# A change to a kernel

A Trainium2 kernel in Tile. Each change is traced through the code before it is run; then its result is given, and at the end why.

## The inputs

From the reference program:

~~~python
D_MODEL = 2048
BATCH = 1
SEQ = 256
DEPTH = 2
GRID_W = 64
MIX_WIDTH = D_MODEL
HALF = MIX_WIDTH // 2
HEAD_DIM = 128
NA_HEADS = HALF // HEAD_DIM
NA_WIN_ROWS_MAX = 8
NA_WIN_COLS = 16
HG_HEADS = HALF // HEAD_DIM
HG_EXPAND = 128
HG_FDIM = HG_HEADS * HG_EXPAND
HG_VDIM = HALF // HG_HEADS
HG_CHUNK = 64
POOL_WINDOWS = (2, 4, 8, 16)
POOL_GROUPS = len(POOL_WINDOWS)
POOL_GROUP_DIM = HALF // POOL_GROUPS
GQA_Q_HEADS = HALF // HEAD_DIM
GQA_KV_HEADS = 2
KV_W = GQA_KV_HEADS * HEAD_DIM
Q_BLOCK = 128
ROPE_THETA = 10000.0
FFN_HIDDEN = -(-8 * D_MODEL // (3 * 256)) * 256
AB_IN = 3 * HALF + 2 * HG_FDIM + HG_FDIM + 2 * HALF
CD_IN = HALF + HALF + 2 * KV_W
N_AB = (DEPTH + 1) // 2
N_CD = DEPTH // 2
DN_ALPHA = (2 * DEPTH) ** 0.25
DN_BETA = (8 * DEPTH) ** -0.25
LN_EPS = 1e-5
RMS_EPS = 1e-6
kernel_name = "hybrid_natten_hgrn2_pool_gqa_encoder"
_drawn_inputs = setup_inputs
def setup_inputs(seed: int = 0) -> dict:
    key = jax.random.key(seed)
    ks = jax.random.split(key, 19)
    n = jax.random.normal
    f32 = jnp.float32
    return {
        "x": n(ks[0], (BATCH, SEQ, D_MODEL), f32),
        "ab_w_in": n(ks[1], (N_AB, D_MODEL, AB_IN), f32) * D_MODEL ** -0.5,
        "ab_w_out": n(ks[2], (N_AB, MIX_WIDTH, D_MODEL), f32) * (MIX_WIDTH ** -0.5 * DN_BETA),
        "na_rpb": 0.1 * n(ks[3], (N_AB, NA_HEADS, 2 * NA_WIN_ROWS_MAX - 1, 2 * NA_WIN_COLS - 1), f32),
        "hg_lb_logits": 0.5 * n(ks[4], (N_AB, HG_FDIM), f32),
        "hg_norm_w": 1.0 + 0.1 * n(ks[5], (N_AB, HALF), f32),
        "cd_w_in": n(ks[6], (N_CD, D_MODEL, CD_IN), f32) * D_MODEL ** -0.5,
        "cd_w_out": n(ks[7], (N_CD, MIX_WIDTH, D_MODEL), f32) * (MIX_WIDTH ** -0.5 * DN_BETA),
        "pool_w": n(ks[8], (N_CD, POOL_GROUPS, POOL_GROUP_DIM, POOL_GROUP_DIM), f32) * POOL_GROUP_DIM ** -0.5,
        "pool_scale": 1.0 + 0.1 * n(ks[9], (N_CD, HALF), f32),
        "d_q_norm": 1.0 + 0.1 * n(ks[10], (N_CD, HEAD_DIM), f32),
        "d_k_norm": 1.0 + 0.1 * n(ks[11], (N_CD, HEAD_DIM), f32),
        "ln_mix_g": 1.0 + 0.1 * n(ks[12], (DEPTH, D_MODEL), f32),
        "ln_mix_b": 0.02 * n(ks[13], (DEPTH, D_MODEL), f32),
        "ffn_w_gate": n(ks[14], (DEPTH, D_MODEL, FFN_HIDDEN), f32) * D_MODEL ** -0.5,
        "ffn_w_up": n(ks[15], (DEPTH, D_MODEL, FFN_HIDDEN), f32) * D_MODEL ** -0.5,
        "ffn_w_down": n(ks[16], (DEPTH, FFN_HIDDEN, D_MODEL), f32) * (FFN_HIDDEN ** -0.5 * DN_BETA),
        "ln_ffn_g": 1.0 + 0.1 * n(ks[17], (DEPTH, D_MODEL), f32),
        "ln_ffn_b": 0.02 * n(ks[18], (DEPTH, D_MODEL), f32),
    }
def setup_inputs(seed=0):
    import zlib
    import numpy as np
    out = dict(_drawn_inputs(seed))
    spreads = {}
    factors = {'na_rpb': 8.0, 'hg_norm_w': 3.546, 'd_q_norm': 8.0, 'd_k_norm': 8.0, 'pool_scale': 2.727}
    for name, (base, spread) in spreads.items():
        noise = np.random.default_rng([zlib.crc32(name.encode()), seed]).standard_normal(out[name].shape)
        drawn = base * np.exp(spread * noise) if base else spread * noise
        out[name] = __import__('jax').numpy.asarray(drawn.astype(out[name].dtype))
    for name, factor in factors.items():
        out[name] = (out[name] * factor).astype(out[name].dtype)
    return out
~~~

## The kernel

This version passes the check below. Parts that the changes do not touch are left out, as marked.

~~~python
import math
from contextlib import ExitStack
import numpy as np
import concourse.bass as bass
import concourse.tile as tile
from concourse import mybir
from concourse._compat import with_exitstack
from concourse.masks import make_identity
F32 = mybir.dt.float32
F32R = mybir.dt.float32r
I32 = mybir.dt.int32
AF = mybir.ActivationFunctionType
ALU = mybir.AluOpType
PSUM = bass.MemoryType.PSUM
P = 128
T = 256
NT = T // P
D = 2048
KT = D // P
NCH = 512
HEADS = 8
# ... lines 22 to 28 left out
ALPHA = 4.0 ** 0.25
# ... lines 30 to 33 left out
A_Q, A_K, A_V, H_Q, H_FF, H_FB, H_I, H_G = (8 * i for i in range(8))
def ab_plan():
    def chunk(kind, i):
        if kind in ("g", "v"):
            return [(H_G if kind == "g" else A_V) + 4 * i + a for a in range(4)]
        first, second = {"hgz": (H_FF, H_FB), "hgq": (H_Q, H_I), "qk": (A_Q, A_K)}[kind]
        return [first + 2 * i, first + 2 * i + 1, second + 2 * i, second + 2 * i + 1]
    return [((kind, i), chunk(kind, i)) for kind, i in AB_ORDER]
def cd_plan():
    return [
        ("kv", list(range(16, 20))),
        (("q", 0), list(range(8, 12))),
        (("q", 1), list(range(12, 16))),
        (("c", 0), list(range(0, 4))),
        (("c", 1), list(range(4, 8))),
    ]
AB_ORDER = (('hgz', 0), ('hgq', 0), ('hgz', 1), ('hgq', 1), ('g', 0), ('v', 0), ('qk', 0), ('qk', 1), ('hgz', 2), ('hgq', 2), ('hgz', 3), ('hgq', 3), ('v', 1), ('qk', 2), ('qk', 3), ('g', 1))
AB_OUT_GROUPS = (2, 0, 1, 3)
CD_OUT_GROUPS = (2, 0, 3, 1)
FIRST_STEP = 5
HELD = 6
# ... lines 55 to 63 stand in the diff
    mult, add, sub = ALU.mult, ALU.add, ALU.subtract
    cp = ctx.enter_context(tc.tile_pool(name="cp", bufs=1))
    wp = ctx.enter_context(tc.tile_pool(name="wp", bufs=1))
    ap_ = ctx.enter_context(tc.tile_pool(name="acts", bufs=1))
    sm = ctx.enter_context(tc.tile_pool(name="sm", bufs=4))
    banks = {}
    def open_banks(kind):
        if banks:
            banks["stack"].close()
        stack = ctx.enter_context(ExitStack())
        pool = stack.enter_context(tc.tile_pool(name="ps", bufs=1, space=PSUM, reuse_waits="tile"))
        banks.update(stack=stack, pool=pool, kind=kind)
    def bank(tag, bufs):
        return banks["pool"].tile([P, NCH], F32, tag=tag, name=tag, bufs=bufs)
    open_banks("uses")
    mhalf = cp.tile([P, 32], F32, name="mhalf")[:, :8]
    nc.gpsimd.memset(mhalf, -0.5)
    ident = cp.tile([P, P], F32, name="ident")
    make_identity(nc, ident)
    def acc():
        return bank("acc", 3 if banks["kind"] == "uses" else 4)
    def trp():
        return bank("tr", 2) if banks["kind"] == "uses" else bank("un", 4)
    def mxp():
        return bank("mx", 3)
    def transpose(o, src, eye):
        return nc.tensor.transpose(o, src, eye)
    def split(hi, lo, src):
        nc.scalar.copy(hi, src)
        return nc.vector.tensor_tensor(lo, src, hi.bitcast(F32), op=sub).ins
    pending = []
    rings = [(wp, 4)]
    turn = [0]
    def open_ring(pool, bufs):
        rings.append((pool, bufs))
        turn[0] = -12
# ... lines 100 to 106 stand in the diff
        held[0] -= 1
        slots = [r for r in rings for _ in range(r[1])]
        pool, bufs = rings[0] if turn[0] < 0 else slots[turn[0] * 3 % len(slots) if len(slots) % 3 else turn[0] % len(slots)]
        turn[0] += 1
        with tc.high_priority(offset=400):
            raw = wp.tile([P, 2, NCH], F32, tag="raw", name="raw", bufs=4)
            hi = pool.tile([P, 2, NCH], F32R, tag="whi", name="whi", bufs=bufs)
            lo = pool.tile([P, 2, NCH], F32R, tag="wlo", name="wlo", bufs=bufs)
            parts = 1 + len(between)
            n = 2 // parts
            for i in range(parts):
                if i:
                    between[i - 1]()
                s = slice(i * n, (i + 1) * n)
                load = nc.sync.dma_start(raw[:, s, :], src[:, s, :])
                if first[0]:
                    tc.keep_in_program_order(load)
                last_load[0] = load.ins
# ... lines 125 to 141 stand in the diff
        def step():
            if next(pending[0], None) is None:
                pending.pop()
        def mms(i, tok, pin=False, kks=(0, 1)):
            hi, lo = loaded[i]
            for kk in kks:
                xh, xl = lhs(tok, halves[i][1][kk])
                to = halves[i][2] if len(halves[i]) > 2 else 0
                same = [j for j in range(n) if len(halves[j]) < 3 or halves[j][2] == to]
                first = i == same[0] and kk == 0
                last = i == same[-1] and kk == 1
                o = outs[tok][to] if len(halves[i]) > 2 else outs[tok]
                mm3(o, (xh, xl), (hi[:, kk, :], lo[:, kk, :]), first and not seeded, last, pin, skip_group_check=seeded)
        if tok_major:
            for i, half in enumerate(halves):
                src = half[0]
                if pending and i >= FREE:
                    held[0] = 1
                loaded.append(load_half(src))
            for tok in range(NT):
                for i in range(n):
                    if pending and i >= FIRST_STEP:
                        step()
                    mms(i, tok, True)
                    if pending and tok == 0:
                        held[0] = HELD
                while pending:
                    step()
                if after:
                    after(tok)
        else:
            for i, half in enumerate(halves):
                src = half[0]
                loaded.append(load_half(src, before(i) if before else ()))
# ... lines 176 to 182 stand in the diff
    def rstd_of(var, n, scale=None, eps=LN_EPS):
        r = sm.tile([P, 8], F32, tag="rstd", name="rstd", bufs=6)
        if scale is None:
            nc.vector.tensor_scalar(r[:, :n], var, eps, None, op0=add)
        else:
            nc.vector.tensor_scalar(r[:, :n], var, scale, eps, op0=mult, op1=add)
        nc.gpsimd.tensor_tensor(r[:, :n], r[:, :n], mhalf[:, :n], op=ALU.pow)
        return r
    def new_xT():
        xh = [ap_.tile([P, KT, P], F32R, tag=f"xTh{t}", name=f"xTh{t}") for t in range(NT)]
        xl = [ap_.tile([P, KT, P], F32R, tag=f"xTl{t}", name=f"xTl{t}") for t in range(NT)]
        return xh, xl
    def new_yT():
        yh = ap_.tile([P, 4, T], F32R, tag="yTh", name="yTh", bufs=3)
        yl = ap_.tile([P, 4, T], F32R, tag="yTl", name="yTl", bufs=3)
        return yh, yl
    def fourth():
        return tuple(ap_.tile([P, 4, T], F32R, tag=n, name=n, bufs=1) for n in ("y4h", "y4l"))
    def x_lhs(xT):
        return lambda tok, k: (xT[0][tok][:, k, :], xT[1][tok][:, k, :])
    def y_lhs(groups):
        def f(tok, k):
            g = groups[k // 4]
            s = slice(tok * P, (tok + 1) * P)
            return g[0][:, k % 4, s], g[1][:, k % 4, s]
        return f
    def transpose4(src, hi, lo, ahead_by=0):
        t = trp()
        for k in range(4):
            transpose(t[:, k * P : (k + 1) * P], src[:, k * P : (k + 1) * P], ident)
        v = t.rearrange("p (k t) -> p k t", k=4)
        with tc.high_priority(offset=ahead_by):
            return split(hi, lo, v)
    def split_tile(pool, shape, src, tag, bufs=1):
        hi = pool.tile(shape, F32R, tag=tag + "h", name=tag + "h", bufs=bufs)
        lo = pool.tile(shape, F32R, tag=tag + "l", name=tag + "l", bufs=bufs)
        if src is not None:
            split(hi, lo, src)
        return hi, lo
    def mm3(o, lhs, rhs, start, stop, pin=False, **more):
        for n, (a, b) in enumerate(((1, 0), (0, 0), (0, 1))):
            ins = nc.tensor.matmul(o, lhs[a], rhs[b], start=start and n == 0, stop=stop and n == 2, **more)
            if pin:
                tc.keep_in_program_order(ins)
    def at(pair, *ix):
        return pair[0][ix], pair[1][ix]
    def new_stats():
        return [sm.tile([P, 4, 6], F32, tag=f"st{t}", name=f"st{t}", bufs=1) for t in range(NT)]
    def residual_tools(res, gam, bet, stats):
# ... lines 232 to 234 left out
        def evac(tok, n, psum, seeded, keep=False):
# ... lines 236 to 243 left out
        def norm(tok, xT=None, out_rows=None, late={}):
# ... lines 245 to 250 left out
            def centre(j):
                r, g, _ = cols(j)
                return nc.vector.scalar_tensor_tensor(r, late.get(j, r), mv[:, 0:1], g, op0=sub, op1=mult)
            def scale(j):
                r, _, b = cols(j)
# ... lines 256 to 258 left out
            if out_rows is None:
                for j in range(4):
                    centre(j)
                for j in range(4):
                    r, _, b = cols(j)
# ... lines 264 to 267 left out
            else:
                for j in (3, 0, 1):
                    tc.keep_in_program_order(centre(j))
                r, _, b = cols(3)
# ... lines 272 to 279 left out
        def flip(tok, xT):
            for j in range(4):
                s = slice(j * NCH, (j + 1) * NCH)
                r = res[tok][:, s]
                with tc.high_priority(offset=1000):
                    t = mxp() if j % 2 else trp()
                    for k in range(4):
                        tc.keep_in_program_order(transpose(t[:, k * P : (k + 1) * P], r[:, k * P : (k + 1) * P], ident))
                    hi, lo = (x[tok][:, 4 * j : 4 * j + 4, :] for x in xT)
                    v = t.rearrange("p (k t) -> p k t", k=4)
                    act = nc.scalar.copy(hi, v)
                    dve = nc.vector.tensor_tensor(lo, v, hi.bitcast(F32), op=sub)
                if j == 3:
                    ahead[:] = [dve.ins, act.ins]
                yield j
        return seed, evac, norm
    def load_gb(pool, i, which):
        g = pool.tile([P, D], F32, tag="gam", name="gam", bufs=1)
        b = pool.tile([P, D], F32, tag="bet", name="bet", bufs=1)
        nc.sync.dma_start(g, a[f"ln_{which}_g"][i : i + 1, :].to_broadcast([P, D]))
        nc.sync.dma_start(b, a[f"ln_{which}_b"][i : i + 1, :].to_broadcast([P, D]))
        return g, b
    def out_proj(w, order, groups, res, gb):
        seed, evac, norm = residual_tools(res, *gb, new_stats())
        lhs = y_lhs(groups)
        xT = new_xT()
        for n in range(4):
            outs = [acc() for _ in range(NT)]
            for tok in range(NT):
                if n == 3:
                    seed(tok, n, outs[tok], ALPHA)
            halves = [(w[n, 2 * g + i], two(4 * g + 2 * i)) for g in order for i in range(2)]
            def after(tok):
                with tc.high_priority(offset=1000 if n == 3 else 0):
                    evac(tok, n, outs[tok], n == 3, n == 3)
                    if n == 3:
# ... lines 316 to 496 stand in the diff
        open_ring(keep(f"er{layer}"), 4)
        open_ring(later_pool(stack, f"e{layer}"), 3)
        turn[0] = 0
        fp = later_pool(stack, f"g{layer}")
# ... lines 501 to 507 stand in the diff
            for j in range(2):
                evac(tok, j, outs[tok][j], True)
        outs = [[acc(), None] for _ in range(NT)]
        for tok in range(NT):
            outs[tok][1] = mxp()
        for j in range(2):
            for tok in range(NT):
                seed(tok, j, outs[tok][j], 1.0)
        def before(i):
            if i in (2, 3):
                flips.pop(0)()
            return ()
        mm_chunk(some((0, 1), [(ci, j, j) for ci in range(2) for j in range(2)]), yl, outs, after=both, before=before, seeded=True)
        if cdp:
            consts.append(cdp)
        ends = [[None, None, acc(), mxp()] for _ in range(NT)]
        for j in (2, 3):
            for tok in range(NT):
                seed(tok, j, ends[tok][j], 1.0)
        norms = []
        def after(tok):
            if tok == 0:
                with tc.issue_after(last_load[0]):
                    norms.append(residual_tools(res, *load_gb(fp, layer, "ffn"), stats)[2])
# ... lines 532 to 535 left out
        mm_chunk(some((2, 3), [(ci, j, j) for j in (2, 3) for ci in range(2)]), yl, ends, tok_major=True, after=after, seeded=True)
# ... lines 537 to 562 left out
    def ab_mixer(mp, xT, yT):
# ... lines 564 to 585 left out
        lg, ex, rs, lbp, lb, om = (sm.tile([P, HEADS], F32, name=n, bufs=1) for n in ("lg", "ex", "rs", "lbp", "lb", "om"))
# ... lines 587 to 599 left out
        lhs = x_lhs(xT)
        obn, hg, vn = {}, {}, {}
        def pair(tag, bufs=2):
            return mp.tile([P, 2, T], F32, tag=tag, name=tag, bufs=bufs)
        def nat(outs, scale=None):
# ... lines 605 to 635 left out
        def hgq(i, outs):
# ... lines 637 to 667 left out
            for l, m in enumerate(LEVELS + (P,)):
                def cut(x, which):
                    return x.rearrange("p h (b w m) -> p (h b) w m", w=2, m=m)[:, :, which, :]
                qq, kk = pair("qq"), pair("kk")
# ... lines 672 to 690 left out
            kk = pair("kk")
# ... lines 692 to 727 left out
        def gate(j, outs):
# ... lines 729 to 739 left out
        def natten(i, outs):
# ... lines 741 to 755 left out
            for h in range(2):
# ... lines 757 to 762 left out
                for qt in range(NT):
                    nc.vector.tensor_tensor_reduce(
# ... lines 765 to 767 left out
                        scale=1.0,
# ... lines 769 to 781 left out
        for c, ((kind, i), _) in enumerate(ab_plan()):
# ... lines 783 to 806 left out
            raw = wp.tile([P, 2, NT, T], F32, tag="raw", name="braw", bufs=4)
# ... lines 808 to 810 left out
    def cd_mixer(mp, consts, xT, yT):
        lhs = x_lhs(xT)
# ... lines 813 to 904 left out
        waiting = []
        for c, (kind, _) in enumerate(cd_plan()):
# ... lines 907 to 916 left out
            elif kind[0] == "q":
                for work in waiting:
# ... lines 919 to 922 left out
            else:
                pool(kind[1], outs)
                while waiting:
                    waiting.pop()()
    xT = new_xT()
    yT = [new_yT() for _ in range(3)] + [fourth()]
    with tc.tile_pool(name="wab", bufs=1) as wab:
        rings.append((wab, 2))
        with tc.tile_pool(name="ab", bufs=1) as mp:
            ab_mixer(mp, xT, yT)
    rings.pop()
    rp = ctx.enter_context(tc.tile_pool(name="res", bufs=1))
    res = [rp.tile([P, D], F32, name=f"res{t}") for t in range(NT)]
    for tok in range(NT):
        nc.sync.dma_start(res[tok], a["x"][tok * P : (tok + 1) * P, :])
    def later_pool(stack, name):
        return stack.enter_context(tc.tile_pool(name=name, bufs=1, reuse_waits="tile"))
# ... lines 940 to 943 left out
        stack = ExitStack()
# ... lines 945 to 950 left out
        xT = out_proj(w, groups, yT, res, load_gb(fp, i, "mix"))
        return ffn(i, xT, res, fp, close, keep, last)
    consts = []
    xT = layer_end(0, a["ab_out"], AB_OUT_GROUPS, yT, False)
    yT = [new_yT() for _ in range(3)] + [fourth()]
    with tc.tile_pool(name="cd", bufs=1, reuse_waits="tile") as mp:
# ... lines 957 to 971 left out
        lo, hi = np.clip(pos - w // 2, 0, T), np.clip(pos + w // 2, 0, T)
# ... lines 973 to 1053 left out
~~~

## The check

Each version is built for the chip and then run in the instruction-level simulator with its race detector on. The run must end, and the outputs must be finite and agree with the reference within bounds. A version can fail by a data race, a semaphore race, a deadlock, NaN or inf, wrong values, a read of memory that it has not written, or a refusal by the build. The simulator fills memory that was never written with NaN and refuses most reads of bytes that still belong to an earlier tile. Tile gives a tile its slot at its first write; tiles of one tag take their slots in the order in which the code first writes them, while other ready work may be reordered; a deadlock over slots is found when the kernel is built. The race detector takes semaphore waits and drains, with what follows from them, as order. Queue order serves between TensorE's matmuls and transposes, except in the row-tile case below; on another engine it does not order a compute instruction's write after an earlier compute instruction's read, whatever the distance. It also counts as data races, when nothing orders them, two engines on one PSUM bank and 32-partition quadrant, reads included; two matmuls from different row tiles of one tiling mode into one bank and quadrant; and two Pool instructions in which different Q7 cores both read or both write the same 16 partitions, the cores being counted from each operand's start partition. A wait on an engine's compute instruction covers its earlier compute instructions. Most reads of SBUF or PSUM bytes last written under another tensor's name are refused, padding included.

## Change 1, to the kernel above

~~~diff
--- before.py
+++ after.py
@@ -55,9 +55,117 @@
 FREE = 7
 ROUNDS = (((2, 3), (0, 1)), ((4, 5), (2, 3)), ((6, 7), (4, 5)), ((8, 9), (6, 7)), ((10,), (8,)))
 LAST = (9, 10)
-SEVEN = (3, 4, 5, 6, 7)
-GAPS = (1, 1, 1, 1, 2)
-ORDER = (3, 0, 4, 5, 1, 6, 7, 2)
+SEVEN = (2, 3, 4, 5, 6, 7)
+HALF = "ppssspsssp"
+class Place:
+    def __init__(self, make, old):
+        self.make, self.old, self.tile, self.users = make, old, None, []
+    def get(self):
+        if self.tile is None:
+            self.tile = self.make()
+        return self.tile
+class Plan:
+    COST = {"PE": {512: 227, 128: 90}, "DVE": {1024: 1140, 512: 610, 256: 350}, "ACT": {1024: 980, 512: 560}}
+    def __init__(self, tc):
+        self.tc, self.ops, self.rings, self.wrote, self.read = tc, [], {}, {}, {}
+    def place(self, tag, bufs, make):
+        ring = self.rings.setdefault(tag, [])
+        ring.append(Place(make, ring[-bufs] if len(ring) >= bufs else None))
+        if len(ring) > 1:
+            ring[-1].before = ring[-2]
+        return ring[-1]
+    def op(self, engine, size, fn, reads=(), writes=(), times=1, lag=0, due=0):
+        cost = 50 if engine == "SP" else self.COST[engine][size] * times
+        i = len(self.ops)
+        needs = {}
+        for x in reads:
+            if x in self.wrote:
+                needs[self.wrote[x]] = 1
+            self.read.setdefault(x, []).append(i)
+        for x in writes:
+            if x in self.wrote:
+                needs[self.wrote[x]] = 1
+            for r in self.read.pop(x, ()):
+                needs.setdefault(r, 0)
+            self.wrote[x] = i
+        for place, _ in (*reads, *writes):
+            if isinstance(place, Place) and i not in place.users:
+                place.users.append(i)
+        needs.pop(i, None)
+        first = [p for p, _ in writes if isinstance(p, Place) and p.users == [i]]
+        self.ops.append((engine, cost, size, fn, needs, first, lag))
+        return i
+    def run(self):
+        ops = self.ops
+        n = len(ops)
+        needs = [dict(o[4]) for o in ops]
+        for i, o in enumerate(ops):
+            for p in o[5]:
+                if p.old:
+                    for u in p.old.users:
+                        needs[i].setdefault(u, 0)
+                if getattr(p, "before", None):
+                    needs[i].setdefault(p.before.users[0], 0)
+            needs[i].pop(i, None)
+        users = [[] for _ in ops]
+        for i in range(n):
+            for j in needs[i]:
+                users[j].append(i)
+        order, left, queue = [], [len(x) for x in needs], [i for i in range(n) if not needs[i]]
+        while queue:
+            i = queue.pop()
+            order.append(i)
+            for j in users[i]:
+                left[j] -= 1
+                if not left[j]:
+                    queue.append(j)
+        assert len(order) == n
+        due, t = [1e12] * n, 0
+        pe = [i for i in range(n) if ops[i][0] == "PE"]
+        for i in pe:
+            due[i], t = t, t + ops[i][1]
+        for i in reversed(order):
+            own = 4500 if ops[i][0] == "SP" else ops[i][1] + ops[i][6] + 100
+            for j in users[i]:
+                due[i] = min(due[i], due[j] - own)
+        ready, left = [0.0] * n, [len(x) for x in needs]
+        free = dict.fromkeys(("PE", "ACT", "DVE", "SP"), 0.0)
+        open_ = {e: {i for i in range(n) if ops[i][0] == e and not left[i]} for e in free}
+        queue, at, start, bus = 0, 0.0, [0.0] * n, 0.0
+        for _ in range(n):
+            best = None
+            for e in free:
+                if e == "PE":
+                    picks = [pe[queue]] if queue < len(pe) and not left[pe[queue]] else []
+                else:
+                    picks = open_[e]
+                if picks:
+                    t = max(free[e], min(ready[i] for i in picks))
+                    c = min((t, due[i], i) for i in picks if ready[i] <= t)
+                    best = c if best is None else min(best, c)
+            t, _, i = best
+            e, cost, _, _, _, _, lag = ops[i]
+            open_[e].discard(i)
+            queue += e == "PE"
+            start[i], free[e] = t, t + cost
+            end = t + cost + lag
+            if e == "SP":
+                bus = max(t + 1600, bus) + ops[i][2] / 360 * 1000
+                end = bus + 300
+            for j in users[i]:
+                x = end if needs[j][i] else t + cost
+                ready[j] = max(ready[j], x + (100 if ops[j][0] != e else 0))
+                left[j] -= 1
+                if not left[j]:
+                    open_[ops[j][0]].add(j)
+        self.start = start
+        seen = set()
+        for i in sorted(range(n), key=lambda i: (start[i], i)):
+            with self.tc.high_priority(offset=400):
+                for ins in ops[i][3]():
+                    if ops[i][0] in seen:
+                        self.tc.keep_in_program_order(ins)
+                    seen.add(ops[i][0])
 @with_exitstack
 def trunk(ctx: ExitStack, tc: tile.TileContext, a, out):
     nc = tc.nc
@@ -100,7 +208,6 @@
     ahead = []
     held = [0]
     last_load = [None]
-    low = []
     first = [True]
     def load_half(src, between=()):
         behind = ahead if held[0] > 0 else ()
@@ -125,17 +232,10 @@
                 with ExitStack() as order:
                     for ins in behind:
                         order.enter_context(tc.issue_after(ins))
-                    low.append(split(hi[:, s, :], lo[:, s, :], raw[:, s, :]))
+                    split(hi[:, s, :], lo[:, s, :], raw[:, s, :])
         return hi, lo
     def two(k):
         return k, k + 1
-    later = []
-    def half_done(n=1):
-        for entry in list(later):
-            entry[0] -= n
-            if entry[0] <= 0:
-                later.remove(entry)
-                entry[1]()
     def mm_chunk(halves, lhs, outs, tok_major=False, after=None, before=None, seeded=False):
         n = len(halves)
         loaded = []
@@ -176,7 +276,6 @@
                 for kks in ((0,), (1,)) if before and i == 0 else ((0, 1),):
                     for tok in range(NT):
                         mms(i, tok, kks=kks)
-                half_done()
             if after:
                 for tok in range(NT):
                     after(tok)
@@ -316,181 +415,304 @@
                         norm(tok, xT, late={3: outs[tok]})
             mm_chunk(halves, lhs, outs, tok_major=(n == 3), after=after, seeded=(n == 3))
         return xT
-    def forms_of(sp, xT, out, seven, tag):
-        n = len(seven)
-        xs = sp.tile([P, NT, 2 * n, P], F32, tag="rs", name="xs", bufs=2)
-        fs = sp.tile([P, 4, n, P], F32, tag="z", name="fs", bufs=2)
-        yield
-        for t in range(NT):
-            s = slice(2 * seven[0], 2 * seven[0] + 2 * n)
-            nc.vector.tensor_tensor(xs[:, t], xT[0][t][:, s, :].bitcast(F32), xT[1][t][:, s, :].bitcast(F32), op=add)
-            yield
-        x11, x12, x21, x22 = (xs[:, t, e : 2 * n : 2, :] for t in range(2) for e in range(2))
-        e, f, g, h = (fs[:, i] for i in range(4))
-        nc.vector.tensor_tensor(e, x22, x21, op=sub)
-        nc.vector.tensor_tensor(f, e, x11, op=add)
-        yield
-        nc.vector.tensor_tensor(g, x11, x21, op=sub)
-        nc.vector.tensor_tensor(h, x12, f, op=sub)
-        yield
-        hi, lo = split_tile(sp, [P, 4, n, P], fs, tag)
-        for i, p in enumerate(seven):
-            x = lambda t, k: (xT[0][t][:, k, :], xT[1][t][:, k, :])
-            e, f, g, h = (at((hi, lo), slice(None), j, i) for j in range(4))
-            out[p] = {"11": x(0, 2 * p), "12": x(0, 2 * p + 1), "22": x(1, 2 * p + 1), "e": e, "f": f, "g": g, "h": h}
-    def load_seven(sp, src, room):
-        with tc.high_priority(offset=400):
-            raw = sp.tile([P, 4, NCH], F32, tag="rs", name="rs", bufs=2)
-            hi = sp.tile([P, 4, NCH], F32R, tag="sh", name="sh", bufs=2)
-            lo = sp.tile([P, 4, NCH], F32R, tag="sl", name="sl", bufs=2)
-            z = sp.tile([P, 2, NCH], F32, tag="z", name="z", bufs=2)
-            last_load[0] = nc.sync.dma_start(raw, src).ins
-            nc.vector.tensor_tensor(z, raw[:, 0:3:2], raw[:, 3:4].to_broadcast([P, 2, NCH]), op=add)
-            nc.vector.tensor_tensor(raw[:, 2], z[:, 0], raw[:, 2], op=add)
-            split(hi[:, :2], lo[:, :2], raw[:, 0:3:2])
-            split(hi[:, 2:], lo[:, 2:], z)
-            nc.vector.tensor_tensor(room, raw[:, 2], raw[:, 1], op=add)
-        return lambda i: (hi[:, i, :], lo[:, i, :]), room
     BEGIN = ((0, "11", "c11"), (1, "f", "c12"), (2, "e", "c22"), (3, "g", "c21"))
-    def unit(sp, w, lhs, forms, y, down, flips):
-        def run(n):
-            for _ in range(n):
-                next(down, None)
-        run(1)
-        for _ in range(NT):
-            flips.pop(0)()
-        run(1)
-        b = {n: bank("un", 4) for n in ("c11", "c12", "c22", "c21")}
-        edge, room = {}, None
-        for i, (p, gap) in enumerate(zip(SEVEN, GAPS)):
-            if i % 2:
-                room = ap_.tile([P, 4, T], F32R, tag=("y4h", "y4l")[i // 2], name="ze4", bufs=1)
-                room = room.rearrange("p (e a) t -> p e (a t)", e=2).bitcast(F32)
-            own = room[:, (i + 1) % 2] if i else sp.tile([P, NCH], F32, tag="ze", name="ze", bufs=1)
-            wt, edge[p] = load_seven(sp, w[p], own)
-            for j, x, name in BEGIN:
-                mm3(b[name], forms[p][x], wt(j), i == 0, i == len(SEVEN) - 1, True)
-            if i == len(SEVEN) - 1:
-                with tc.high_priority(offset=1000):
-                    g0, g1 = (sp.tile([P, NCH], F32, tag=n, name=n, bufs=1) for n in ("g0", "g1"))
-                    nc.scalar.copy(g0, b["c11"])
-                    nc.vector.tensor_tensor(g1, b["c12"], g0, op=sub)
-                    nc.vector.tensor_tensor(b["c12"], g1, b["c22"], op=sub)
-                    nc.vector.tensor_tensor(g1, g1, b["c21"], op=sub)
-                    nc.scalar.activation(b["c21"], g1, AF.Copy, scale=-1.0)
-                    nc.vector.tensor_tensor(b["c22"], g1, b["c22"], op=sub)
-            run(gap)
-        left = {n: 2 * (8 - len(SEVEN)) + (n != "c22") * len(SEVEN) for n in b}
-        def product(name, x, wt):
-            left[name] -= 1
-            mm3(b[name], x, wt, False, left[name] == 0, True, skip_group_check=True)
-        for p in ORDER:
-            if p in SEVEN:
-                hi, lo = load_half(w[p][:, 1:3])
-                for i, x, name in ((0, "12", "c11"), (1, "h", "c12")):
-                    product(name, forms[p][x], (hi[:, i, :], lo[:, i, :]))
-                with tc.high_priority(offset=400):
-                    ends = split_tile(sp, [P, NCH], edge[p], "zf", 2)
-                product("c21", forms[p]["22"], ends)
-                half_done()
-                continue
-            for n, ks in ((0, (2 * p, 2 * p + 1)), (1, (2 * p + 1, 2 * p))):
-                hi, lo = load_half(w[p][:, 2 * n : 2 * n + 2])
+    def inner(layer, sp, xT, y4, res):
+        plan = Plan(tc)
+        w, wd = a[f"gu{layer}"], a[f"down{layer}"]
+        lhs = x_lhs(xT)
+        forms, flips = {}, []
+        def tile_of(pool, shape, tag, bufs, dtype=F32):
+            return plan.place(tag, bufs, lambda: pool.tile(shape, dtype, tag=tag, name=tag, bufs=bufs))
+        def of_bank(tag):
+            return plan.place(tag, 4, lambda: bank(tag, 4))
+        def parts(hi, lo, src, size, high, low, reads, at=0):
+            plan.op("ACT", size, lambda: [nc.scalar.copy(high(), src())], reads, [(hi, at)])
+            plan.op(
+                "DVE",
+                size,
+                lambda: [nc.vector.tensor_tensor(low(), src(), high().bitcast(F32), op=sub)],
+                [*reads, (hi, at)],
+                [(lo, at)],
+            )
+        def load(place, src, size):
+            plan.op("SP", size, lambda: [nc.sync.dma_start(place.get(), src)], (), [(place, 0)])
+        def piece(src):
+            raw = tile_of(wp, [P, 2, NCH], "raw", 4)
+            hi, lo = (tile_of(wp, [P, 2, NCH], n, 4, F32R) for n in ("whi", "wlo"))
+            load(raw, src, 524)
+            parts(hi, lo, raw.get, 1024, hi.get, lo.get, [(raw, 0)])
+            return lambda j: ((hi, 0), (lo, 0), lambda: (hi.get()[:, j, :], lo.get()[:, j, :]))
+        def product(o, x, wt, begin, end, more=(), **kw):
+            hi, lo, get = wt
+            xs = x if callable(x) else lambda: x
+            def fn():
+                x, r = xs(), get()
+                for n, (i, j) in enumerate(((1, 0), (0, 0), (0, 1))):
+                    yield nc.tensor.matmul(o.get(), x[i], r[j], start=begin and n == 0, stop=end and n == 2, **kw)
+            plan.op("PE", NCH, fn, [hi, lo, *more], [(o, 0)], 3, 250)
+        def make_forms(n, seven):
+            k = len(seven)
+            xs, fs = tile_of(sp, [P, NT, 2 * k, P], "rs", 2), tile_of(sp, [P, 4, k, P], "z", 1)
+            hi, lo = (tile_of(sp, [P, 4, k, P], f"f{n}{e}", 1, F32R) for e in "hl")
+            s = slice(2 * seven[0], 2 * seven[0] + 2 * k)
+            for t in range(NT):
+                plan.op(
+                    "DVE",
+                    k * 256,
+                    lambda t=t: [
+                        nc.vector.tensor_tensor(
+                            xs.get()[:, t], xT[0][t][:, s, :].bitcast(F32), xT[1][t][:, s, :].bitcast(F32), op=add
+                        )
+                    ],
+                    (),
+                    [(xs, t)],
+                )
+            both = [(xs, 0), (xs, 1)]
+            x = lambda t, e: xs.get()[:, t, e : 2 * k : 2, :]
+            f = lambda i: fs.get()[:, i]
+            for i, l, r, op, on in (
+                (0, lambda: x(1, 1), lambda: x(1, 0), sub, ()),
+                (1, lambda: f(0), lambda: x(0, 0), add, (0,)),
+                (2, lambda: x(0, 0), lambda: x(1, 0), sub, ()),
+                (3, lambda: x(0, 1), lambda: f(1), sub, (1,)),
+            ):
+                plan.op(
+                    "DVE",
+                    256,
+                    lambda i=i, l=l, r=r, op=op: [nc.vector.tensor_tensor(f(i), l(), r(), op=op)],
+                    [*both, *((fs, j) for j in on)],
+                    [(fs, i)],
+                )
+            parts(hi, lo, fs.get, k * 512, hi.get, lo.get, [(fs, i) for i in range(4)])
+            for i, p in enumerate(seven):
+                own = [(hi, 0), (lo, 0)]
+                forms[p] = {
+                    "11": (lhs(0, 2 * p), ()),
+                    "12": (lhs(0, 2 * p + 1), ()),
+                    "22": (lhs(1, 2 * p + 1), ()),
+                    **{
+                        m: (lambda j=j, i=i: (hi.get()[:, j, i], lo.get()[:, j, i]), own)
+                        for j, m in enumerate("efgh")
+                    },
+                }
+        views = [v.rearrange("p (e a) t -> p e (a t)", e=2).bitcast(F32)[:, e] for v in y4 for e in range(2)]
+        def edge_place(i):
+            if 1 <= i <= 4:
+                return plan.place(f"ze{i}", 1, lambda: views[i - 1])
+            return tile_of(sp, [P, NCH], f"ze{i}", 1)
+        def load_seven(src, i):
+            raw = tile_of(sp, [P, 4, NCH], "rs", 2)
+            z = tile_of(sp, [P, 2, NCH], "z", 1)
+            hi, lo = (tile_of(sp, [P, 4, NCH], n, 2, F32R) for n in ("sh", "sl"))
+            ze = edge_place(i)
+            load(raw, src, 1049)
+            r, g = raw.get, z.get
+            tt = nc.vector.tensor_tensor
+            plan.op(
+                "DVE",
+                1024,
+                lambda: [tt(g(), r()[:, 0:3:2], r()[:, 3:4].to_broadcast([P, 2, NCH]), op=add)],
+                [(raw, 0)],
+                [(z, 0)],
+            )
+            plan.op("DVE", 512, lambda: [tt(r()[:, 2], g()[:, 0], r()[:, 2], op=add)], [(z, 0), (raw, 0)], [(raw, 1)])
+            for n, src, reads in ((0, lambda: r()[:, 0:3:2], [(raw, 0), (raw, 1)]), (1, g, [(z, 0)])):
+                h, l = ((lambda x=x, n=n: x.get()[:, 2 * n : 2 * n + 2]) for x in (hi, lo))
+                parts(hi, lo, src, 1024, h, l, reads, n)
+            plan.op("DVE", 512, lambda: [tt(ze.get(), r()[:, 2], r()[:, 1], op=add)], [(raw, 0), (raw, 1)], [(ze, 0)])
+            return lambda j: ((hi, j // 2), (lo, j // 2), lambda: (hi.get()[:, j], lo.get()[:, j])), ze
+        def flip():
+            g, gread, y, tok = flips.pop(0)
+            t = of_bank("un")
+            s = slice(tok * P, (tok + 1) * P)
+            plan.op(
+                "PE",
+                P,
+                lambda: (transpose(t.get()[:, k * P : (k + 1) * P], g()[:, k * P : (k + 1) * P], ident) for k in range(4)),
+                [gread],
+                [(t, 0)],
+                4,
+                250,
+            )
+            v = lambda: t.get().rearrange("p (k t) -> p k t", k=4)
+            plan.op("ACT", 512, lambda: [nc.scalar.copy(y.get()[0][:, :, s], v())], [(t, 0)], [(y, ("h", tok))])
+            plan.op(
+                "DVE",
+                512,
+                lambda: [nc.vector.tensor_tensor(y.get()[1][:, :, s], v(), y.get()[0][:, :, s].bitcast(F32), op=sub)],
+                [(t, 0), (y, ("h", tok))],
+                [(y, ("l", tok))],
+            )
+        def gated(tok, gate, up, y):
+            g = tile_of(sp, [P, NCH], f"g{tok}", 1)
+            plan.op("ACT", 512, lambda: [nc.scalar.activation(g.get(), gate.get(), AF.Silu)], [(gate, 0)], [(g, 0)])
+            plan.op(
+                "DVE",
+                512,
+                lambda: [nc.vector.tensor_tensor(g.get(), g.get(), up.get(), op=mult)],
+                [(g, 0), (up, 0)],
+                [(g, 0)],
+            )
+            flips.append((g.get, (g, 0), y, tok))
+        def new_y():
+            return plan.place("y", 3, new_yT)
+        def whole(c, y):
+            gate, up = [], []
+            for i in range(8):
+                wt = piece(w[c, i][:, :2])
+                if not i:
+                    gate = [of_bank("acc") for _ in range(NT)]
                 for tok in range(NT):
                     for kk in range(2):
-                        product(f"c{tok + 1}{n + 1}", lhs(tok, ks[kk]), (hi[:, kk, :], lo[:, kk, :]))
-                half_done()
-        with tc.high_priority(offset=1000):
-            for tok in range(NT):
-                g = sp.tile([P, NCH], F32, tag=f"g{tok}", name=f"g{tok}", bufs=1)
-                nc.scalar.activation(g, b[f"c{tok + 1}1"], AF.Silu)
-                nc.vector.tensor_tensor(g, g, b[f"c{tok + 1}2"], op=mult)
-                s = slice(tok * P, (tok + 1) * P)
-                flips.append(lambda g=g, s=s: transpose4(g, y[0][:, :, s], y[1][:, :, s], 1000))
-    def down_steps(w, chunks, ys, res, start):
-        lhs = y_lhs(ys)
-        step = len(chunks)
-        for first in range(0, 4, step):
-            ns = range(first, first + step)
-            outs = {n: [acc() for _ in range(NT)] for n in ns}
-            r = {n: [res[tok][:, n * NCH : (n + 1) * NCH] for tok in range(NT)] for n in ns}
-            fresh = start and first == 0
-            if not fresh:
-                with tc.high_priority(offset=400):
+                        product(gate[tok], lhs(tok, 2 * i + kk), wt(kk), (i, kk) == (0, 0), (i, kk) == (7, 1))
+                if i == 3:
+                    for _ in range(NT):
+                        flip()
+            for i in range(8):
+                wt = piece(w[c, i][:, 2:])
+                if not i:
+                    up = [of_bank("un") for _ in range(NT)]
+                for tok in range(NT):
+                    for kk in range(2):
+                        product(up[tok], lhs(tok, 2 * i + 1 - kk), wt(kk), (i, kk) == (0, 0), (i, kk) == (7, 1))
+            for tok in range(NT):
+                gated(tok, gate[tok], up[tok], y)
+        def unit(w, y, down):
+            run = lambda: next(down, None)
+            run()
+            for _ in range(NT):
+                flip()
+            run()
+            b = {n: of_bank("un") for n in ("c11", "c12", "c22", "c21")}
+            edge = {}
+            for i, p in enumerate(SEVEN):
+                wt, edge[p] = load_seven(w[p], i)
+                for j, x, name in BEGIN:
+                    v, more = forms[p][x]
+                    product(b[name], v, wt(j), i == 0, i == len(SEVEN) - 1, more)
+                if i == len(SEVEN) - 1:
+                    g0, g1 = (tile_of(sp, [P, NCH], n, 1) for n in ("g0", "g1"))
+                    o = {n: (lambda n=n: b[n].get()) for n in b}
+                    tt = nc.vector.tensor_tensor
+                    def minus(to, toget, x, xget, y, yget):
+                        plan.op(
+                            "DVE", 512, lambda: [tt(toget(), xget(), yget(), op=sub)], [(x, 0), (y, 0)], [(to, 0)], 1, 50
+                        )
+                    plan.op("ACT", 512, lambda: [nc.scalar.copy(g0.get(), o["c11"]())], [(b["c11"], 0)], [(g0, 0)])
+                    minus(g1, g1.get, b["c12"], o["c12"], g0, g0.get)
+                    minus(b["c12"], o["c12"], g1, g1.get, b["c22"], o["c22"])
+                    minus(g1, g1.get, g1, g1.get, b["c21"], o["c21"])
+                    plan.op(
+                        "ACT",
+                        512,
+                        lambda: [nc.scalar.activation(o["c21"](), g1.get(), AF.Copy, scale=-1.0)],
+                        [(g1, 0)],
+                        [(b["c21"], 0)],
+                        1,
+                        50,
+                    )
+                    minus(b["c22"], o["c22"], g1, g1.get, b["c22"], o["c22"])
+                run()
+            left = {n: 2 * (8 - len(SEVEN)) + (n != "c22") * len(SEVEN) for n in b}
+            def more(name, x, wt):
+                left[name] -= 1
+                v, reads = x
+                product(b[name], v, wt, False, left[name] == 0, reads, skip_group_check=True)
+            plain = [(p, n) for p in range(8) if p not in SEVEN for n in range(2)]
+            seven = list(SEVEN)
+            for kind in HALF:
+                if kind == "s":
+                    p = seven.pop(0)
+                    wt = piece(w[p][:, 1:3])
+                    more("c11", forms[p]["12"], wt(0))
+                    more("c12", forms[p]["h"], wt(1))
+                    hi, lo = (tile_of(sp, [P, NCH], n, 2, F32R) for n in ("zfh", "zfl"))
+                    parts(hi, lo, edge[p].get, 512, hi.get, lo.get, [(edge[p], 0)])
+                    more("c21", forms[p]["22"], ((hi, 0), (lo, 0), lambda hi=hi, lo=lo: (hi.get(), lo.get())))
+                    continue
+                p, n = plain.pop(0)
+                wt = piece(w[p][:, 2 * n : 2 * n + 2])
+                ks = (2 * p + n, 2 * p + 1 - n)
+                for tok in range(NT):
+                    for kk in range(2):
+                        more(f"c{tok + 1}{n + 1}", (lhs(tok, ks[kk]), ()), wt(kk))
+            for tok in range(NT):
+                gated(tok, b[f"c{tok + 1}1"], b[f"c{tok + 1}2"], y)
+        def down_steps(chunks, ys, start):
+            step = len(chunks)
+            for first in range(0, 4, step):
+                ns = range(first, first + step)
+                outs = {n: [of_bank("acc") for _ in range(NT)] for n in ns}
+                r = {n: [res[tok][:, n * NCH : (n + 1) * NCH] for tok in range(NT)] for n in ns}
+                fresh = start and first == 0
+                for n in ns:
+                    for tok in range(NT):
+                        if not fresh:
+                            o, v, key = outs[n][tok], r[n][tok], (f"res{tok}", n)
+                            fn = lambda o=o, v=v: [
+                                nc.scalar.activation(o.get(), v, AF.Copy, scale=ALPHA if start else 1.0)
+                            ]
+                            plan.op("ACT", 512, fn, [key], [(o, 0)], 1, 50)
+                for ci, c in enumerate(chunks):
                     for n in ns:
-                        for tok in range(NT):
-                            nc.scalar.activation(outs[n][tok], r[n][tok], AF.Copy, scale=ALPHA if start else 1.0)
-            for ci, c in enumerate(chunks):
-                for n in ns:
-                    for i in range(2):
-                        hi, lo = load_half(w[n, 2 * c + i])
-                        for tok in range(NT):
-                            for kk in range(2):
-                                begin = (ci, i, kk) == (0, 0, 0)
-                                end = (ci, i, kk) == (step - 1, 1, 1)
-                                x = lhs(tok, 4 * ci + 2 * i + kk)
-                                mm3(outs[n][tok], x, (hi[:, kk, :], lo[:, kk, :]), fresh and begin, end, True, skip_group_check=not fresh)
-                        half_done()
-                        if (ci, i) == (step - 1, 1):
+                        for i in range(2):
+                            wt = piece(wd[n, 2 * c + i])
                             for tok in range(NT):
-                                if fresh:
-                                    nc.vector.scalar_tensor_tensor(r[n][tok], r[n][tok], ALPHA, outs[n][tok], op0=mult, op1=add)
-                                else:
-                                    nc.scalar.copy(r[n][tok], outs[n][tok])
-                        yield
+                                for kk in range(2):
+                                    begin = (ci, i, kk) == (0, 0, 0)
+                                    end = (ci, i, kk) == (step - 1, 1, 1)
+                                    s, y, k = slice(tok * P, (tok + 1) * P), ys[ci], 2 * i + kk
+                                    x = lambda y=y, k=k, s=s: tuple(e[:, k, s] for e in y.get())
+                                    more = [(y, (e, tok)) for e in "hl"]
+                                    product(outs[n][tok], x, wt(kk), fresh and begin, end, more, skip_group_check=not fresh)
+                            if (ci, i) == (step - 1, 1):
+                                for tok in range(NT):
+                                    o, v, key = outs[n][tok], r[n][tok], (f"res{tok}", n)
+                                    if fresh:
+                                        fn = lambda o=o, v=v: [
+                                            nc.vector.scalar_tensor_tensor(v, v, ALPHA, o.get(), op0=mult, op1=add)
+                                        ]
+                                    else:
+                                        fn = lambda o=o, v=v: [nc.scalar.copy(v, o.get())]
+                                    plan.op("DVE" if fresh else "ACT", 512, fn, [(o, 0), key], [key])
+                            yield
+        for n in range(len(SEVEN) // 2):
+            make_forms(n, SEVEN[2 * n : 2 * n + 2])
+        ys = {0: new_y()}
+        for tok in range(NT):
+            z = edge_place(1 + tok)
+            flips.append((z.get, (z, 0), ys[0], tok))
+        y = new_y()
+        whole(1, y)
+        ys[1] = y
+        for units, chunks in ROUNDS:
+            down = down_steps(chunks, [ys[c] for c in chunks], chunks[0] == 0)
+            for c in units:
+                ys[c] = new_y()
+                unit(w[c], ys[c], down)
+            assert next(down, None) is None
+        plan.run()
+        groups = [ys[c].get() for c in LAST]
+        return groups, [lambda g=g, y=y, t=t: transpose4(g(), *(e[:, :, t * P : (t + 1) * P] for e in y.get()), 1000) for g, _, y, t in flips]
     def ffn(layer, xT, res, mix_pool, close_mix, keep, last):
         lhs = x_lhs(xT)
         w = a[f"gu{layer}"]
-        def whole(c, first):
-            gouts = [acc() for _ in range(NT)]
-            sil = {}
-            def silu(tok):
-                if sps:
-                    sil[tok] = sps[0].tile([P, NCH], F32, tag=f"g{tok}", name=f"g{tok}", bufs=1)
-                else:
-                    sil[tok] = mix_pool.tile([P, NCH], F32, tag="sil", name="sil", bufs=3)
-                nc.scalar.activation(sil[tok], gouts[tok], AF.Silu)
-            mm_chunk([(w[c, i][:, :2], (2 * i, 2 * i + 1)) for i in range(8)], lhs, gouts, tok_major=first, after=silu)
-            uouts = [mxp() for _ in range(NT)]
-            y = new_yT()
-            def gated(tok):
-                with tc.high_priority(offset=1000):
-                    nc.vector.tensor_tensor(sil[tok], sil[tok], uouts[tok], op=mult)
-                s = slice(tok * P, (tok + 1) * P)
-                work = lambda: transpose4(sil[tok], y[0][:, :, s], y[1][:, :, s], 0 if first else 1000)
-                if first:
-                    later.append([4 + tok, work])
-                else:
-                    flips.append(work)
-            mm_chunk([(w[c, i][:, 2:], (2 * i + 1, 2 * i)) for i in range(8)], lhs, uouts, after=gated)
-            return y
+        y4 = fourth()
+        sil = y4[0].rearrange("p (e a) t -> p e (a t)", e=2).bitcast(F32)
+        gouts = [acc() for _ in range(NT)]
+        def silu(tok):
+            nc.scalar.activation(sil[:, tok], gouts[tok], AF.Silu)
+        mm_chunk([(w[0, i][:, :2], (2 * i, 2 * i + 1)) for i in range(8)], lhs, gouts, tok_major=True, after=silu)
+        uouts = [mxp() for _ in range(NT)]
+        def gated(tok):
+            with tc.high_priority(offset=1000):
+                nc.vector.tensor_tensor(sil[:, tok], sil[:, tok], uouts[tok], op=mult)
+        mm_chunk([(w[0, i][:, 2:], (2 * i + 1, 2 * i)) for i in range(8)], lhs, uouts, after=gated)
+        close_mix()
         stack = ExitStack()
-        forms, making, sps, flips = {}, [], [], []
-        def make():
-            with tc.issue_after(low[-1]):
-                for _ in range(2):
-                    if next(making[0], "end") == "end":
-                        making.pop(0)
-                        if not making:
-                            return
-            later.append([1, make])
-        def change_rooms():
-            close_mix()
-            sps.append(later_pool(stack, f"sp{layer}"))
-            for n, e in enumerate((2, 4, 5)):
-                making.append(forms_of(sps[0], xT, forms, SEVEN[2 * n : e], f"f{n}"))
-            later.append([1, make])
-        groups = {c: None for c in range(2)}
-        groups[0] = whole(0, True)
-        later.append([6, change_rooms])
-        groups[1] = whole(1, False)
         open_banks("units")
+        groups, flips = inner(layer, later_pool(stack, f"sp{layer}"), xT, y4, res)
         wd = a[f"down{layer}"]
-        for units, chunks in ROUNDS:
-            down = down_steps(wd, chunks, [groups[c] for c in chunks], res, chunks[0] == 0)
-            for c in units:
-                groups[c] = new_yT()
-                unit(sps[0], w[c], lhs, forms, groups[c], down, flips)
         stack.close()
         open_banks("uses")
         cdp = None if last else keep("cdc")
@@ -501,7 +723,7 @@
         nxt = None if last else new_xT()
         stats = new_stats()
         seed, evac, _ = residual_tools(res, None, None, stats)
-        yl = y_lhs([groups[c] for c in LAST])
+        yl = y_lhs(groups)
         def some(ns, order):
             return [(wd[n, 2 * LAST[ci] + i], two(4 * ci + 2 * i), j) for ci, j, n in order for i in range(2)]
         def both(tok):
~~~

### Trace

1. Hunks in order.
   - Constants: `SEVEN` grows to six entries. `HALF`, `Place` and `Plan` are new.
   - `low`, `later` and `half_done` are removed.
   - `forms_of`, `load_seven`, `unit` and `down_steps` become `inner`, which records ops and emits them in model order. Tags are `rs` 2, `z` 1 (was 2), `sh`/`sl` 2, `f0..f2` h/l, `ze0`, `ze5`, `g0/g1`, `zfh/zfl`, `whi/wlo/raw` 4, `y` 3, and banks `acc` 4 and `un` 4.
   - `ffn` runs chunk 0 as before, with `sil` in `y4[0]`, then calls `inner` under `open_banks("units")`.
   - `yl` takes the returned groups.

2. Counts. `HALF = "ppssspsssp"` has 4 p and 6 s. `plain` holds (0,0),(0,1),(1,0),(1,1), and `SEVEN` has 6. `left` is 4 for c22 and 10 for the others. c11 gets 2 products from each of (0,0) and (1,0), plus 6 from s, so 10. c22 gets 4. All reach zero exactly. Down steps: two chunks give 2 × 8 = 16 yields against 2 units × (1+1+6) = 16; one chunk gives 8 against 8. These agree.

3. Algebra of `load_seven`. z0 = raw0+raw3, z1 = raw2+raw3, raw2 = z0+raw2, edge = raw2+raw1, as before. The op that overwrites `raw[:, 2]` reads `(z, 0)`, so it follows the op that reads the old `raw[:, 2]`. Values are right in this order.

4. Seeds in PSUM. Non-fresh `acc` tiles are written by ScalarE and then accumulated without a start. ScalarE writes leave `has_written` alone, as the Trainium skill's PSUM page states, so earlier bits decide. The `acc` banks last held 512-column matmuls from the fresh round, so their bits are set. The four `un` banks are opened with `i == 0` starts. `minus` never takes two PSUM inputs. Legal.

5. Space. sp before: rs 16, z 8, sh/sl 32, ze 2, g 4, forms 20, zf 8 = 90 KiB. After: rs 16, z 4, 32, ze 4, g 4, forms 24, zf 8 = 92 KiB. Growth is 2 KiB = 2048 bytes. The rest depends on pools in left-out lines, so the total cannot be formed.

6. Flips left after `plan.run()`. They read `g0/g1` of `sp` after `stack.close()`, as the old lambdas did. `sil` is `y4[0]` halves 0 and 1, and `views[0]`, `views[1]` are the same bytes of the same tile. The writer is `gated` in `ffn`, before the plan. Closed by `views = [v.rearrange(...)... for v in y4 for e in range(2)]`.

7. How does `Plan` guard a slot? `first = [p for p, _ in writes if isinstance(p, Place) and p.users == [i]]`, and only ops in `first` get `for u in p.old.users: needs[i].setdefault(u, 0)`. A second op that writes another part of the same tile gets no such need unless it depends on the first. Question: is there a tile whose parts are written independently?

8. xs: `t=1` writes `(xs, 1)` with no reads and no need on `t=0`. fs: op 2 (g) needs xs only. By hand the early DVE picks go xs0 t0 at 0, xs0 t1 at 610, fs0 ops from 1220 to 2620, xs1 from 2620, fs0's lo at 3840. Due times favour the older form, so these come out in order here. Luck of timing, but no failure follows from it.

9. sh/sl: `parts(hi, lo, src, 1024, h, l, reads, n)` runs for n=0 and then n=1. The n=0 copy is the first user of `sh`. The n=1 copy reads only `(z, 0)` and writes `(hi, 1)`, a fresh key. So it has no need on the n=0 copy or on the users of the `sh` two places back. The `lo` write for n=1 is alike. Only rs and z hold it back.

10. Run unit(2)'s loads in the model. rs_0's old is xs1, rs_1's old is xs2, rs_2's old is rs_0.
    - sh_0 and sh_1 are the first two places, so their splits are free. ze0 is free too, so rs_0's users finish and rs_2 loads, while PE still works on `whole(1)`: 16 pieces × 4 × 681 = 43.6 µs.
    - z_2 needs z_1's users only (copy and lo for n=1), which are not held by PE. DVE work up to z_2: forms about 11.3 µs, two sevens about 9.3 µs, z_2 1.1 µs. In the spare 1.6 µs of each 2.7 µs piece this ends near 40 µs.
    - The n=1 copy of sh_2 then starts on an idle ACT. PE reaches sh_0's products only after whole(1), a down step, the silu and gating, two flips and another down step, past 50 µs.

11. Does it recur? Yes, with more room. In the half phase (about 23 µs) the next unit's ze_0 waits only for the first `s` edge split; rs_2 follows; z_2 and the sh_2 n=1 copy come in that phase. ACT work left then includes `piece` copies, `zfh` copies, both silu ops and the flip copies.

12. What does the emission do? `run` sorts by `start`, and `tc.keep_in_program_order(ins)` pins each engine. The sh_2 n=1 copy is the real first write of sh_2, since `get()` makes the tile there. `sh` has `bufs=2`, both slots held by sh_0 and sh_1. The copy waits for sh_0's release, so for PE products of sh_0. Those are pinned behind flip transposes, which read `g0/g1` written after silu on ACT. That silu is pinned behind the waiting copy. The cycle: ACT copy(sh_2, n=1) → PE sh_0 products → PE flips → ACT silu → ACT copy. No priority breaks it, as both queues are pinned.

13. Could an edge prevent the early start? The `before` link is also given only to ops in `first`. `assert len(order) == n` checks only the recorded needs, which lack this one. The `due` time only ranks ops that are ready; an idle ACT takes whatever is ready. Nothing printed delays the copy.

14. Other rings. `y` writes its lo half after its hi, so it follows the first. `raw`, `whi`, `z` in `load_seven` and the banks have one first writer that the others depend on. Only split-written `sh/sl`, xs and fs are exposed.

15. Weighing. The arithmetic, bits and names hold. The space total stays open at +2 KiB. The slot cycle on `sh` follows from the needs and the pins; exact times are estimates, but the margin in the half phase is wide. The forecast is a deadlock over slots found when the kernel is built.

Verdict before the run: it deadlocks (chance of passing: 27 in 100).

### Result

The version deadlocked.

~~~text
DeadlockException: Deadlock detected!
Tile sh_5111 (needed by I-5112, InstTensorCopy from kernel.py::429) is waiting for a slot of tag 'sh' (without tag= or offset=, a tile's tag is its name) of pool 'sp0' (bufs=2); all of that tag's slots are held by sh_4985, sh_5056.
Tile raw_5152 (needed by I-5153, InstDMACopy from kernel.py::438) is waiting for a slot of tag 'raw' (without tag= or offset=, a tile's tag is its name) of pool 'wp' (bufs=4); all of that tag's slots are held by raw_5041, raw_5071, raw_5100, raw_5123.
If the tiles on a line above must be live at the same time, raise bufs= for their tag or give some of them another tag.
  line 1273, in kernel: build(nc, arrays)
  line 1266, in build: with tile.TileContext(nc, schedule_with_timeline_sim=True) as tc:
~~~

## Trying a fix

Steps 9 and 12 found this: I-5112 is the copy that first writes sh_5111 while sh_4985 and sh_5056 hold both `sh` slots; raw_5152 is likely stalled behind it. The slot edges go to every writer, since steps 8 and 9 show that a later part may come first.

~~~diff
--- before.py
+++ after.py
@@ -93,5 +93,5 @@
                 place.users.append(i)
         needs.pop(i, None)
-        first = [p for p, _ in writes if isinstance(p, Place) and p.users == [i]]
+        first = [p for p, _ in writes if isinstance(p, Place)]
         self.ops.append((engine, cost, size, fn, needs, first, lag))
         return i
~~~

Every writer of a place now follows the old slot's users and the predecessor's first user, whichever half is picked first, so `sh`, `sl`, `xs`, `fs` and `y` all close. The added edges point backward in recording order, so no cycle enters the plan. The open risks are the 2 KiB of added space, a later slot cycle with unpinned work outside the plan, and races in code that the deadlock hid. A pass is more likely than not. Chance of passing: 66 in 100.

The patched version passed the check.

The patched version passed: the deadlock is gone, and the added 2 KiB, the values and the race check raise nothing further; it was not run on a chip. The patch cures the fault by giving the model a wait that Tile imposes anyway. What it gives up is the modelled early start of a later part, an overlap that the slots did not allow. The same line also covers `y`, `xs` and `fs`, which no run tested alone.

## Why change 1 failed

The deciding rule, from the scheduler's code and Tile's slot handling, is that any op which may write a tile first must be ordered after the users of the tile whose slot it takes. Before the change no model chose the order: `load_seven` issued its splits in code order without `keep_in_program_order`, so other ready ScalarE work could pass a split that waited for a slot.

On a chip. The build stops while the instructions are being ordered, so no program exists and nothing reaches a chip.

The trace in hindsight. The forecast was right, with the right cause. Steps 7, 9 and 13 decided it.

Step 10: "z_2 needs z_1's users only (copy and lo for n=1)". z_1's users also include the add that writes it and the add into `raw[:, 2]`, and z_2 needs the load of rs_2, which it reads.

Step 12: "That silu is pinned behind the waiting copy". For the case of step 10 this is false: `whole(1)`'s gate silu is ready after 8 of 16 pieces, about 22 µs, before the copy near 40. The flip's ScalarE copies close that cycle: `c22` and `c21` take the `un` slots of the two flip banks, so the products of sh_0 into them wait for copies that are pinned behind the waiting one. Later piece copies can close it too; the silu link can hold only in the half phase.

Step 14: "Only split-written `sh/sl`, xs and fs are exposed". `y` is too: the token 1 copy writes `("h", 1)` with no need on token 0's.

The patched version leaves tile sizes and arithmetic alone, so its pass bears out steps 2 to 4 and closes the space total that step 5 left open: the 2 KiB fit.

To carry over. When a hand-made scheduler reorders and pins instructions, list every op that writes any part of a ring tile and check that each one that may come first, not only the first recorded, has the need on the users of the tile whose slot it takes, either itself or through an op that it waits for.
